# A change to a kernel

A Trainium2 kernel in raw Bass. Each change is traced through the code before it is run; then its result is given, and at the end why.

## The inputs

From the reference program:

~~~python
D_MODEL = 1024
BATCH = 1
SEQ = 256
DEPTH = 2
MIX_WIDTH = D_MODEL
CONV_CH = MIX_WIDTH // 2
CONV_GROUPS = 8
CONV_K = 31
DIFF_WIDTH = MIX_WIDTH - CONV_CH
HEAD_DIM = 64
N_DIFF_HEADS = DIFF_WIDTH // (2 * HEAD_DIM)
D_FF = 2816
NUM_BUCKETS = 32
MAX_DISTANCE = 128
BLOCK_Q = 128
EPS = 1e-6
IN_COLS = 2 * CONV_CH + 3 * DIFF_WIDTH
CHUNK = 64
N_MIXERS = 2
N_A_LAYERS = (DEPTH + 1) // 2
N_B_LAYERS = DEPTH // 2
RET_HEADS = 4
RET_QK_DIM = D_MODEL // RET_HEADS
RET_V_DIM = 2 * RET_QK_DIM
RET_V_WIDTH = RET_HEADS * RET_V_DIM
RET_IN_WIDTH = 2 * D_MODEL + 2 * RET_V_WIDTH
ROPE_BASE = 10000.0
SGU_BLOCK = 128
SGU_GROUPS = 8
SGU_FFN = 6 * D_MODEL
SGU_HALF = SGU_FFN // 2
SGU_GROUP_DIM = SGU_HALF // SGU_GROUPS
PEER_HEADS = 8
PEER_NKEYS = 128
PEER_EXPERTS = PEER_NKEYS * PEER_NKEYS
PEER_KEY_DIM = 256
PEER_HALF = PEER_KEY_DIM // 2
PEER_TOPK = 16
PEER_TOKEN_BLOCK = 128
_drawn_inputs = setup_inputs
def setup_inputs(seed=0):
    out = dict(first_inputs(seed))
    for name, value in second_inputs(seed + 1).items():
        if name != "x":
            out[name + "_2"] = value
    return out
def setup_inputs(seed=0):
    import zlib
    import numpy as np
    out = dict(_drawn_inputs(seed))
    spreads = {}
    factors = {'ffn1_norm': 3.404,
     'conv_norm': 10.678,
     'q_norm': 4.033,
     'k_norm': 4.764,
     'subln_norm': 3.705,
     'ffn2_norm': 4.675,
     'norm_mix_2': 2.771,
     'norm_ffn_2': 23.808,
     'sgu_b_in_2': 8.0,
     'sgu_ln_g_2': 27.723,
     'sgu_ln_b_2': 64.0,
     'sgu_b_s_2': 11.794}
    for name, (base, spread) in spreads.items():
        noise = np.random.default_rng([zlib.crc32(name.encode()), seed]).standard_normal(out[name].shape)
        drawn = base * np.exp(spread * noise) if base else spread * noise
        out[name] = __import__('jax').numpy.asarray(drawn.astype(out[name].dtype))
    for name, factor in factors.items():
        out[name] = (out[name] * factor).astype(out[name].dtype)
    return out
~~~

## The kernel

This version passes the check below. Parts that the changes do not touch are left out, as marked.

~~~python
import math
import numpy as np
import concourse.bass as bass
from concourse import mybir
from contextlib import ExitStack
FP = mybir.dt.float32
FR = mybir.dt.float32r
HF = mybir.dt.float16
U32 = mybir.dt.uint32
I32 = mybir.dt.int32
ALU = mybir.AluOpType
ACT = mybir.ActivationFunctionType
X = mybir.AxisListType.X
T = 256
D = 1024
KT = 8
L = 2
EPS = 1e-6
BLK = 8
UNIT = BLK * 128
NRAW = 3
NPAIR = 4
NEG = -1e30
NRING = 38
NLATE = 5
COLS = {}
def _col(name, n):
    at = sum(c for _, c in COLS.values())
    COLS[name] = (at, n)
# ... lines 30 to 41 left out
NCOL = sum(c for _, c in COLS.values())
class Queue:
    def __init__(self, sem):
        self.sem, self.count, self.items, self.seen = sem, 0, [], {}
    def wait(self, *tokens):
        for t in tokens:
            if t is None:
                continue
            if isinstance(t, list):
                self.wait(*t)
                continue
            sem, value = t
            if self.seen.get(id(sem), 0) < value:
                self.seen[id(sem)] = value
                self.items.append(lambda e, sem=sem, value=value: e.wait_ge(sem, value))
    def do(self, fn, after=(), mark=True):
        self.wait(*after)
        if not mark:
            self.items.append(fn)
            return None
        self.count += 1
        self.items.append(lambda e: fn(e).then_inc(self.sem, 1))
        return (self.sem, self.count)
    def dma(self, dst, src, sem, value, after=()):
        self.wait(*after)
        self.items.append(lambda e: e.dma_start(dst, src).then_inc(sem, 16))
        return (sem, value)
    def emit(self, e):
        for item in self.items:
            item(e)
class Slots:
    def __init__(self, bufs):
        self.bufs, self.at, self.tokens = bufs, -1, [[] for _ in bufs]
    def take(self):
        self.at = (self.at + 1) % len(self.bufs)
        return self.at, self.bufs[self.at], self.tokens[self.at]
    def free(self, i, *tokens):
        self.tokens[i] = list(tokens)
def build(nc, a, out):
    ctx = ExitStack()
    with ctx:
        def sb(name, shape, dt=FP):
            return ctx.enter_context(nc.sbuf_tensor(name, shape, dt))[:]
        def sem(name):
            return ctx.enter_context(nc.semaphore(name))
# ... lines 87 to 93 left out
        ones = sb("ones", [128, 128])
# ... lines 95 to 98 left out
        epsc = sb("epsc", [128, 2])
# ... lines 100 to 107 left out
        NA = 29000
        arena_at = (nc.sbuf_base + 31) // 32 * 32
        sb("arena", [128, NA])
        def place(at, *shape, dt=FP):
            n = int(np.prod(shape))
            assert at % 8 == 0 and at + (n if dt is not HF else (n + 1) // 2) <= NA
            v = nc.alloc_sbuf_tensor_at(f"at{at}_{nc.next_id()}", [128, n], dt, offset=arena_at + 4 * at)[:]
            if len(shape) > 1:
                names = "abcd"[:len(shape)]
                v = v.rearrange(f"p ({' '.join(names)}) -> p {' '.join(names)}",
                                **{k: s for k, s in zip(names[1:], shape[1:])})
            return v
        psum = [ctx.enter_context(nc.psum_tensor(f"ps{i}", [128, 512], FP))[:] for i in range(8)]
        scratch = nc.dram_tensor("bias_rows", (4, 384), FP, kind="Internal").ap()
        def col(name, l=0):
            c, n = COLS[(name, l)]
            return cols[:, c:c + n]
        A_BIAS = NA - 4 * 384
        class Carve:
            def __init__(self):
                self.at = 0
            def __call__(self, *shape, dt=FP):
                v = place(self.at, *shape, dt=dt)
                n = int(np.prod(shape))
                self.at += (n if dt is not HF else (n + 1) // 2) + 7 & ~7
                return v
        order = []
        def add(src, n, lo="v", n0=0):
            for i in range(n0, n0 + n):
                order.append((src[i], lo))
# ... lines 138 to 154 left out
        def add_peer(l):
            for n in range(8):
                add(a["peer_q"][l], 1, "p", n)
                if n >= 1:
                    add(a["peer_u"][l], 1, "p", n - 1)
            add(a["peer_u"][l], NRING // 2 - 7, "p", 7)
            for n in range(64):
                add(a["peer_v"][l], 1, "v", n)
                if n + NRING // 2 < 64:
                    add(a["peer_u"][l], 1, "p", n + NRING // 2)
# ... lines 165 to 175 left out
        def fetch(k, after):
            if k < len(order):
                t_raw[k] = sp.dma(raw_t[:, k % NRAW, :], order[k][0], raw_sems[k % NRAW], 16 * (k // NRAW + 1), after=after)
        class Stream:
            def __init__(self):
                self.chunk, self.half = 0, 0
                self.ready, self.n_split, self.n_used = [], 0, 0
                self.pair_free = [[] for _ in range(NPAIR)]
# ... lines 184 to 205 left out
            def next(self, src):
                while self.n_split - self.n_used < NPAIR and self.chunk < len(order):
                    self.split()
                self.n_used += 1
                hi, low, t, i, at = self.ready.pop(0)
                assert at.tensor.name == src.tensor.name and at.offset == src.offset, (at, src)
                return hi, low, t, i
            def free(self, i, tok):
                self.pair_free[i] = [tok]
        stream = Stream()
        class Blocks:
            def __init__(self, src, n=0):
                self.src, self.n, self.k = src, 2 * n, BLK
            def take(self):
                if self.k == BLK:
                    self.hi, self.lo, self.tok, self.slot = stream.next(self.src[self.n // 2])
                    self.n += 1
                    self.k = 0
                c = slice(self.k * 128, (self.k + 1) * 128)
                self.k += 1
                return self.hi[:, c], self.lo[:, c], self.tok
            def used(self, tok):
                if self.k == BLK:
                    stream.free(self.slot, tok)
            def last(self):
                return self.k == BLK
        banks = Slots(psum[0:6])
        sum_bank = psum[7]
        conv_bank = psum[6]
        def mm(o, lhs, rhs, start, stop, after=(), mark=False, loose=False):
            return pe.do(lambda e: e.matmul(o, lhs, rhs, start=start, stop=stop, **({"skip_group_check": True} if loose else {})),
                         after=after, mark=mark)
        def mm3(o, lhs, rhs, start, stop, after=(), mark=False, loose=False):
            mm(o, lhs[0], rhs[0], start, False, after=after, loose=loose)
            mm(o, lhs[0], rhs[1], False, False, loose=loose)
            return mm(o, lhs[1], rhs[0], False, stop, mark=mark, loose=loose)
        def project(blocks, o, rhs, rhs_toks, after=()):
            n = len(rhs)
            for k in range(n):
                hi, lo, tok = blocks.take()
                last = k == n - 1 or blocks.last()
                t = mm3(o, (hi, lo), rhs[k], k == 0, k == n - 1, after=[tok, rhs_toks[k], *(after if k == 0 else ())], mark=last)
                blocks.used(t)
            return t
        def project_rows(src, n, cols_done, t_h):
            vb = [banks.take() for _ in range(2)]
            for u in range(4):
                hi, lo, tok, slot = stream.next(src[2 * n + u // 2])
                for tt in range(2):
                    ts_ = slice(tt * 128, (tt + 1) * 128)
                    for k in range(2):
                        kk = 2 * u + k
                        c = slice(k * 512, (k + 1) * 512)
                        t = mm3(vb[tt][1], (hh_[:, kk, ts_], hl_[:, kk, ts_]), (hi[:, c], lo[:, c]), kk == 0, kk == 7,
                                after=[tok, t_h[kk], *(vb[tt][2] if kk == 0 else ())], mark=k == 1)
                    if u == 3:
                        banks.free(vb[tt][0], cols_done(tt, vb[tt][1], t))
                stream.free(slot, t)
        def split(hi, lo, src, after, after_hi=()):
            t = act.do(lambda e: e.activation(hi, src, ACT.Copy), after=[*after, *after_hi])
            return dve.do(lambda e: e.tensor_tensor(lo, src, hi.bitcast(FP), ALU.subtract), after=[t])
# ... lines 267 to 280 left out
        t_io = dve.do(lambda e: e.tensor_copy(iota16, iof[:, 128:144]))
        act.wait(t_cols, t_x, t_eps)
        dve.wait(t_cols, t_x, t_eps)
        pe.wait(t_ones, t_id, t_half, t_x)
        pool.wait(t_cols)
        t_lams = [None]
        def lambdas():
            t = dve.do(lambda e: e.tensor_tensor(lam[:, 0:4], col("lam_q"), col("lam_k"), ALU.mult))
            bi, b, fr = banks.take()
            t = mm(b[:, 0:4], ones, lam[:, 0:4], True, True, after=[t, *fr], mark=True)
            t = act.do(lambda e, b=b: e.activation(lam[:, 4:8], b[:, 0:4], ACT.Exp), after=[t])
            banks.free(bi, t)
            t = dve.do(lambda e: e.tensor_tensor(lam[:, 8:10], lam[:, 6:8], lam[:, 4:6], ALU.subtract), after=[t])
            for l in range(L):
                li = 0.8 - 0.6 * math.exp(-0.3 * l)
                dve.do(lambda e, l=l, li=li: e.tensor_scalar(lam[:, 10 + l:11 + l], lam[:, 8 + l:9 + l], -li, None, ALU.add), after=[t])
                t_lams[0] = dve.do(lambda e, l=l, li=li: e.tensor_scalar(subg[:, l:l + 1], col("subln_norm", l), 1.0 - li, None, ALU.mult))
# ... lines 298 to 300 left out
        def rstd(r, bank_ap, t_sum, width, after=()):
            t1 = act.do(lambda e: e.activation(r, bank_ap, ACT.Sqrt, scale=1.0 / width, bias=epsc[:, 0:1]),
                        after=[t_sum, *after])
            return dve.do(lambda e: e.reciprocal(r, r), after=[t1]), t1
        state = {"sq": [[], []], "rr": [], "tmp": [[t_io], [], []], "sum_free": [], "conv_free": []}
        def square(m, tok):
            j = m % 2
            return act.do(lambda e: e.activation(sq[:, j, :], x[:, m, :], ACT.Square), after=[tok, *state["sq"][j]])
        def sum_square(m, tok, first, last):
            j = m % 2
            t = mm(sum_bank[:, 0:T], ones, sq[:, j, :], first, last, after=[tok, *(state["sum_free"] if first else ())], mark=True)
            state["sq"][j] = [t]
            if last:
                state["sum"] = t
        def norm(src_toks, gains, shifts=None, dst=None):
            t_r, t_b = rstd(rr, sum_bank[:, 0:T], state["sum"], D, after=state["rr"])
            state["sum_free"] = [t_b]
            toks, t_hi = [], {}
            def lower(m):
                o = tmp_h[:, m % 3, :]
                t = dve.do(lambda e: e.tensor_tensor(hl_[:, m, :], o, hh_[:, m, :].bitcast(FP), ALU.subtract), after=[t_hi[m]])
                state["tmp"][m % 3] = [t]
                toks.append(t)
            for m in range(KT):
                o = tmp_h[:, m % 3, :] if dst is None else dst[:, m, :]
                t = dve.do(lambda e, m=m, o=o: e.scalar_tensor_tensor(o, x[:, m, :], gains[:, m:m + 1], rr, ALU.mult, ALU.mult),
                           after=[t_r, src_toks[m], *(state["tmp"][m % 3] if dst is None else ())])
                state["rr"] = [t]
                if dst is not None:
                    toks.append(t)
                    continue
                if shifts is not None:
                    t = act.do(lambda e, m=m, o=o: e.activation(o, o, ACT.Identity, bias=shifts[:, m:m + 1]), after=[t])
                t_hi[m] = act.do(lambda e, m=m, o=o: e.activation(hh_[:, m, :], o, ACT.Copy), after=[t])
                if m >= 1:
                    lower(m - 1)
            if dst is None:
                lower(KT - 1)
            return toks
        def add_out(blocks, rhs, rhs_toks, t_x, scale):
            toks = []
            for m in range(KT):
# ... lines 343 to 380 left out
        bias = place(A_BIAS, 4, 384)
# ... lines 382 to 392 left out
        def bias_rows():
            bi, b, fr = banks.take()
            t = mm(b[0:4, 0:384], relb, oh, True, True, after=[t_rb, t_oh, *fr], mark=True)
            t = dve.do(lambda e: e.tensor_copy(brow, b[0:4, 0:384]), after=[t])
            banks.free(bi, t)
            t = pool.dma(scratch, brow, s_bi, 16, after=[t])
            for hh in range(4):
                t_b[0] = pool.dma(skew[:, hh * 256:(hh + 1) * 256],
                                  bass.AP(tensor=scratch.tensor, offset=hh * 384, ap=[[1, 128], [1, 256]]), s_bl, 16 * (hh + 1), after=[t])
        def bias_tiles():
            for g in range(2):
                bi, b, fr = banks.take()
                t = mm(b, anti, skew[:, g * 512:(g + 1) * 512], True, True, after=[t_an, t_b[0], *fr], mark=True)
                b3 = b.rearrange("p (h c) -> p h c", h=2)
                dve.do(lambda e, g=g, b3=b3: e.tensor_copy(bias[:, 2 * g:2 * g + 2, 128:384], b3), after=[t], mark=False)
                t_b[1] = dve.do(lambda e, g=g, b3=b3: e.tensor_copy(bias[:, 2 * g:2 * g + 2, 0:128], b3[:, :, 128:256]))
                banks.free(bi, t_b[1])
        def mixer(l, t_x):
# ... lines 411 to 430 left out
            win = Blocks(a["w_in"][l])
            dve.wait(*arena_free[0])
            act.wait(*arena_free[0])
            pool.wait(*arena_free[0])
            t_pad = dve.do(lambda e: e.memset(u[:, :, 0:30], 0.0))
            cw = col("conv_w", l)
# ... lines 437 to 439 left out
            def tap(k, i):
                return cw[:, k * 4 + i:k * 4 + i + 1]
            def conv_dve(k):
                if k == 0:
                    t_y[0] = dve.do(lambda e: e.tensor_scalar(y[:, 0, :], u[:, 0, 0:T], tap(0, 0), cb[:, 0:1], ALU.mult, ALU.add),
                                    after=[t_u[0], t_pad])
                else:
                    t_y[0] = dve.do(lambda e: e.scalar_tensor_tensor(y[:, 0, :], u[:, 0, k:k + T], tap(k, 0), y[:, 0, :], ALU.mult, ALU.add),
                                    after=[t_y[0]])
            t_dg = [[] for _ in range(4)]
            def conv_pe(n):
                i, k, j = 1 + n // 31, n % 31, n % 4
                t = act.do(lambda e: e.activation(diag[j], ident, ACT.Copy, scale=tap(k, i)), after=t_dg[j])
                t = mm(conv_bank[:, 0:T], diag[j], u[:, i, k:k + T], k == 0, k == 30,
                       after=[t, t_u[i], t_pad, *(state["conv_free"] if k == 0 else ())], mark=True)
                t_dg[j] = [t]
                if k == 30:
                    t_y[i] = act.do(lambda e: e.activation(y[:, i, :], conv_bank[:, 0:T], ACT.Identity, bias=cb[:, i:i + 1]), after=[t])
                    state["conv_free"] = [t_y[i]]
            todo_dve, todo_pe = list(range(31)), list(range(62))
            def fill(n_dve, n_pe):
                for k in todo_dve[:n_dve]:
                    conv_dve(k)
                for k in todo_pe[:n_pe]:
                    conv_pe(k)
                del todo_dve[:n_dve], todo_pe[:n_pe]
            def conv_pool():
                i = 3
                for k in range(31):
                    if k == 0:
                        t_y[i] = pool.do(lambda e: e.tensor_scalar(y[:, i, :], u[:, i, 0:T], tap(0, i), cb[:, i:i + 1], ALU.mult, ALU.add),
                                         after=[t_u[i], t_pad])
                    else:
                        j = k % 2
                        t = pool.do(lambda e, k=k, j=j: e.tensor_scalar(ytmp[:, j, :], u[:, i, k:k + T], tap(k, i), None, ALU.mult),
                                    after=[t_y[i]])
                        t_y[i] = pool.do(lambda e, j=j: e.tensor_tensor(y[:, i, :], y[:, i, :], ytmp[:, j, :], ALU.add), after=[t])
            def glu(i):
                bi, b, fr = banks.take()
                project(win, b[:, 0:T], hk, t_h, after=fr)
                t = project(win, b[:, T:2 * T], hk, t_h)
                j = i % 2
                t1 = act.do(lambda e: e.activation(sg[j], b[:, T:2 * T], ACT.Sigmoid), after=[t, *t_sg[j]])
                t2 = dve.do(lambda e: e.tensor_tensor(u[:, i, 30:286], sg[j], b[:, 0:T], ALU.mult), after=[t1])
                t_sg[j] = [t2]
                banks.free(bi, t2)
                t_u.append(t2)
            qkb, t_qk = {}, [None] * 4
            def qk_project(i):
                bi, b, fr = banks.take()
                project(win, b[:, 0:T], hk, t_h, after=fr)
                t = project(win, b[:, T:2 * T], hk, t_h)
                sqj = sqa[i].rearrange("p a b -> p (a b)")
                qkb[i] = (bi, b, act.do(lambda e: e.activation(sqj, b, ACT.Square), after=[t]))
# ... lines 494 to 509 left out
            def v_done(tt, b, t):
                t2 = act.do(lambda e: e.activation(v[:, tt, :], b, ACT.Copy), after=[t])
                t_v.append(t2)
                return t2
# ... lines 514 to 532 left out
            def combine(hh):
                c, acj, sj = hh * 4, ac[hh], s[hh]
                t = dve.do(lambda e: e.reciprocal(den[:, c:c + 4], den[:, c:c + 4]), after=[t_e[hh]])
                t = dve.do(lambda e: e.tensor_scalar(den[:, c + 2:c + 4], den[:, c + 2:c + 4], lam[:, 10 + l:11 + l], None, ALU.mult), after=[t, t_lams[0]])
                dve.do(lambda e: e.tensor_scalar(acj[:, 0:128], sj[:, 0, 0:128], den[:, c:c + 1], None, ALU.mult), after=[t], mark=False)
                t = dve.do(lambda e: e.tensor_scalar(acj[:, 128:384], sj[:, 0, 128:384], den[:, c + 1:c + 2], None, ALU.mult))
                dve.do(lambda e: e.scalar_tensor_tensor(acj[:, 0:128], sj[:, 1, 0:128], den[:, c + 2:c + 3], acj[:, 0:128], ALU.mult, ALU.add), after=[t], mark=False)
                t_comb[hh] = dve.do(lambda e: e.scalar_tensor_tensor(acj[:, 128:384], sj[:, 1, 128:384], den[:, c + 3:c + 4], acj[:, 128:384], ALU.mult, ALU.add))
            t_aT, t_tr, ob = [[], []], [None] * 4, {}
            def turn(hh):
                bi, b, fr = banks.take()
                pe.wait(t_comb[hh], *fr)
                for z in range(3):
                    t = pe.do(lambda e, z=z: e.transpose(b[:, z * 128:(z + 1) * 128], ac[hh][:, z * 128:(z + 1) * 128], ident), mark=z == 2)
                t_tr[hh] = act.do(lambda e: e.activation(aT[hh % 2], b[:, 0:384], ACT.Copy), after=[t, *t_aT[hh % 2]])
                banks.free(bi, t_tr[hh])
            def attend(hh):
                bi, b, fr = banks.take()
                aTj = aT[hh % 2]
                mm(b[:, 0:T], v[:, 0, hh * 128:(hh + 1) * 128], aTj[:, 0:256], True, False, after=[t_tr[hh], *t_v, *fr])
                t = mm(b[:, 128:T], v[:, 1, hh * 128:(hh + 1) * 128], aTj[:, 256:384], False, True, mark=True)
                t_aT[hh % 2] = [t]
                t1 = act.do(lambda e: e.activation(sqa[hh][:, 0, :], b[:, 0:T], ACT.Square), after=[t, *t_sqa[hh]])
                ob[hh] = (bi, b, t1)
# ... lines 557 to 624 left out
        def modulation(l):
            t = dve.do(lambda e: e.tensor_tensor(mod[:, l, :], mod[:, l, :], col("ada_b_2", l), ALU.add), after=[stream.t_ada])
            for w, (name, c) in enumerate((("norm_mix_2", 8), ("norm_ffn_2", 32))):
                t2 = dve.do(lambda e, w=w, name=name, c=c: e.scalar_tensor_tensor(
                    gs[:, l, 8 * w:8 * w + 8], mod[:, l, c:c + 8], 1.0, col(name, l), ALU.add, ALU.mult), after=[t])
            return t2
        A_TRI = A_BIAS - D - 3 * T
# ... lines 632 to 634 left out
        def rotary_table():
# ... lines 636 to 646 left out
            MAGIC = 12582912.0
# ... lines 648 to 660 left out
        def retention(t_x, t_mod):
# ... lines 662 to 674 left out
            fr0 = list(arena_free[0])
            dve.wait(*fr0)
            act.wait(*fr0)
            t_tri, t_d = t_ret["tri"], t_ret["dm"]
            cs = tri[:, 0:2, :]
# ... lines 680 to 700 left out
                def v_done(tt, b, t, c=c):
                    t2 = act.do(lambda e: e.activation(v[:, tt, c * 512:(c + 1) * 512], b, ACT.Copy), after=[t])
                    t_v.append(t2)
                    return t2
# ... lines 705 to 708 left out
            def gate(n):
                bi, b, fr = banks.take()
                project(wg, b[:, 0:T], hk, t_h, after=fr)
                t = project(wg, b[:, T:2 * T], hk, t_h)
                t = act.do(lambda e: e.activation(sg[:, 2 * n:2 * n + 2, :].rearrange("p a b -> p (a b)"), b, ACT.Silu), after=[t])
                banks.free(bi, t)
                t_g.append(t)
            def scores(hh):
                bi, b, fr = banks.take()
                for kk in range(2):
                    mm(b[:, 0:T], k_[hh][:, kk, 0:128], q[hh][:, kk, :], kk == 0, kk == 1, after=[t_q[hh], *fr])
                for kk in range(2):
                    t = mm(b[:, T:384], k_[hh][:, kk, 128:256], q[hh][:, kk, 128:256], kk == 0, kk == 1, mark=kk == 1)
                t_pw[hh] = dve.do(lambda e: e.tensor_tensor(pw[hh], b[:, 0:384], dm[:, hh, :], ALU.mult), after=[t, t_d])
                banks.free(bi, t_pw[hh])
            def attend(hh):
                yb[hh] = []
                for e2 in range(2):
                    bi, b, fr = banks.take()
                    for z in range(2):
                        c = hh * 512 + (2 * e2 + z) * 128
                        mm(b[:, z * T:(z + 1) * T], v[:, 0, c:c + 128], pw[hh][:, 0:T], True, False, after=[t_pw[hh], *t_v, *fr])
                        t2 = mm(b[:, z * T + 128:(z + 1) * T], v[:, 1, c:c + 128], pw[hh][:, T:384], False, True, mark=z == 1)
                    j = 2 * (hh % 2) + e2
                    t3 = act.do(lambda e, b=b, j=j: e.activation(sqa[j].rearrange("p a b -> p (a b)"), b, ACT.Square), after=[t2, *t_sqa[j]])
                    yb[hh].append((bi, b, t3))
            def finish(hh):
                b2i, b2, fr2 = banks.take()
                for z in range(4):
                    j = 2 * (hh % 2) + z // 2
                    t4 = mm(b2[:, 0:T], ones, sqa[j][:, z % 2, :], z == 0, z == 3, after=[yb[hh][z // 2][2], *(fr2 if z == 0 else ())], mark=z == 3)
                t_sqa[2 * (hh % 2)] = t_sqa[2 * (hh % 2) + 1] = [t4]
                r = rs_[hh % 2]
# ... lines 742 to 744 left out
                for e2 in range(2):
                    o = 4 * hh + 2 * e2
                    tj = tmp[e2][:, 0]
                    t5s.append(dve.do(lambda e, o=o, tj=tj: e.tensor_tensor(tj, sg[:, o:o + 2, :], r.unsqueeze(1).broadcast_to([128, 2, T]), ALU.mult),
                                      after=[t_r, t_g[2 * hh + e2], *t_tmp[e2]]))
                t_rs[hh % 2] = [t5s[-1]]
# ... lines 751 to 760 left out
            for n in range(8):
# ... lines 762 to 764 left out
                if n % 2 == 1:
                    attend(n // 2)
                if n % 2 == 0 and n >= 2:
                    finish(n // 2 - 1)
            finish(3)
            t_x = add_out(Blocks(a["ret_out"]), [(cat_hi[:, i, :], cat_lo[:, i, :]) for i in range(16)], t_cat, t_x, mod[:, 0, 16:24])
            arena_free[0] = [t_x[-1]]
            return t_x
        def sgu(t_x):
            carve = Carve()
            u = carve(24, T)
            z_hi = place(0, 24, T, dt=FR)
            v_at = carve.at
            v = carve(2, 3072)
            z_lo = place(v_at, 2, 3072, dt=FR)
            wsT = carve(8, 128)
            bs = carve(8, 128)
            bin_ = carve(3072)
            rs = carve(8, 128)
            tb = carve(24, 128)
            zt = [carve(T) for _ in range(3)]
            st = carve(32)
            junk = carve(512)
            fr0 = list(arena_free[0])
            dve.wait(*fr0)
            act.wait(*fr0)
            t_ws = act.dma(wsT, a["sgu_w_s"], sem("s_ws"), 16, after=fr0)
            t_bs = act.dma(bs.rearrange("p a b -> p (a b)"), a["sgu_b_s"].partition_broadcast(128), sem("s_bs"), 16)
            t_bv = act.dma(bin_, a["sgu_b_v"].partition_broadcast(128), sem("s_bv"), 16)
            t_h = norm(t_x, gs[:, 1, 0:8], shifts=mod[:, 1, 0:8])
            t_vv = []
            for c in range(6):
                def v_done(tt, b, t, c=c):
                    sl = v[:, tt, c * 512:(c + 1) * 512]
                    t2 = dve.do(lambda e: e.tensor_tensor(sl, b, bin_[:, c * 512:(c + 1) * 512], ALU.add), after=[t, t_bv])
                    o = tt * 6 + c
                    t_vv.append(act.do(lambda e: e.activation(sl, sl, ACT.Gelu_apprx_tanh, accum_out=st[:, o:o + 1]), after=[t2]))
                    return t2
                project_rows(a["sgu_v"], c, v_done, t_h)
            t_v = t_vv[-1]
            t_vn = []
            for tt in range(2):
                mu = st[:, 12 + tt:13 + tt]
                t = dve.do(lambda e, tt=tt, mu=mu: e.tensor_reduce(mu, st[:, tt * 6:tt * 6 + 6], X, ALU.add), after=[t_v])
                t = dve.do(lambda e, mu=mu: e.tensor_scalar(mu, mu, -1.0 / 3072, None, ALU.mult), after=[t])
                for c in range(6):
                    t1 = act.do(lambda e, tt=tt, c=c, mu=mu: e.activation(junk, v[:, tt, c * 512:(c + 1) * 512], ACT.Square, bias=mu,
                                                                         accum_out=st[:, 16 + tt * 6 + c:17 + tt * 6 + c]), after=[t] + ([t1] if c else []))
                rv = st[:, 28 + tt:29 + tt]
                t = dve.do(lambda e, tt=tt, rv=rv: e.tensor_reduce(rv, st[:, 16 + tt * 6:22 + tt * 6], X, ALU.add), after=[t1])
                t = act.do(lambda e, rv=rv: e.activation(rv, rv, ACT.Sqrt, scale=1.0 / 3072, bias=epsc[:, 0:1]), after=[t])
                t = dve.do(lambda e, rv=rv: e.reciprocal(rv, rv), after=[t])
                t = dve.do(lambda e, tt=tt, rv=rv, mu=mu: e.tensor_scalar(v[:, tt, :], v[:, tt, :], mu, rv, ALU.add, ALU.mult), after=[t])
                t_vn.append(t)
            t_ws = dve.do(lambda e: e.memset(wsT[64:128, :, 0:64], 0.0), after=[t_ws])
            for g in range(2):
                bi, b, fr = banks.take()
                t = mm(b, ones, wsT.rearrange("p a b -> p (a b)")[:, g * 512:(g + 1) * 512], True, True, after=[t_ws, *fr], mark=True)
                t = dve.do(lambda e, g=g, b=b: e.tensor_copy(rs.rearrange("p a b -> p (a b)")[:, g * 512:(g + 1) * 512], b), after=[t])
                banks.free(bi, t)
            for c in range(24):
                t_tb = dve.do(lambda e, c=c: e.scalar_tensor_tensor(tb[:, c, :], rs[:, c // 3, :], col("sgu_ln_b_2")[:, c:c + 1], bs[:, c // 3, :], ALU.mult, ALU.add),
                              after=[t, t_bs])
            wu = Blocks(a["sgu_u"])
            t_u, t_z, t_zt = [], [], [[], [], []]
            def u_tiles(n):
                bi, b, fr = banks.take()
                project(wu, b[:, 0:T], hk, t_h, after=fr)
                t = project(wu, b[:, T:2 * T], hk, t_h)
                for z in range(2):
                    t1 = act.do(lambda e, z=z: e.activation(u[:, 2 * n + z, :], b[:, z * T:(z + 1) * T], ACT.Gelu_apprx_tanh,
                                                            bias=col("sgu_b_in_2")[:, 2 * n + z:2 * n + z + 1]), after=[t])
                banks.free(bi, t1)
                t_u.extend([t1, t1])
            def z_tiles(n):
                two, tz = (2 * n, 2 * n + 1), {}
                for c in two:
                    bi, b, fr = banks.take()
                    for bb in range(2):
                        t = mm(b[:, bb * 128:(bb + 1) * 128], v[:, bb, c * 128:(c + 1) * 128], wsT[:, c // 3, :], True, True,
                               after=[t_vn[bb], *fr], mark=bb == 1)
                    j = c % 3
                    tz[c] = dve.do(lambda e, c=c, j=j, b=b: e.scalar_tensor_tensor(
                        zt[j].rearrange("p (a b) -> p a b", a=2), b[:, 0:T].rearrange("p (a b) -> p a b", a=2), col("sgu_ln_g_2")[:, c:c + 1],
                        tb[:, c, :].unsqueeze(1).broadcast_to([128, 2, 128]), ALU.mult, ALU.add), after=[t, t_tb, *t_zt[j]])
                    banks.free(bi, tz[c])
                for c in two:
                    j = c % 3
                    tz[c] = dve.do(lambda e, c=c, j=j: e.tensor_tensor(zt[j], zt[j], u[:, c, :], ALU.mult), after=[tz[c], t_u[c]])
                for c in two:
                    tz[c] = act.do(lambda e, c=c: e.activation(z_hi[:, c, :], zt[c % 3], ACT.Copy), after=[tz[c]])
                for c in two:
                    j = c % 3
                    t = dve.do(lambda e, c=c, j=j: e.tensor_tensor(z_lo[:, :, c * 128:(c + 1) * 128], zt[j].rearrange("p (a b) -> p a b", a=2),
                                                                   z_hi[:, c, :].bitcast(FP).rearrange("p (a b) -> p a b", a=2), ALU.subtract), after=[tz[c]])
                    t_zt[j] = [t]
                    t_z.append(t)
            for n in range(12):
                u_tiles(n)
                if n >= 5:
                    z_tiles(n - 5)
            for n in range(7, 12):
                z_tiles(n)
            t_x = add_out(Blocks(a["sgu_out"]), [(z_hi[:, c, :].rearrange("p (a b) -> p a b", a=2), z_lo[:, :, c * 128:(c + 1) * 128]) for c in range(24)], t_z, t_x, mod[:, 1, 16:24])
            arena_free[0] = [t_x[-1]]
            return t_x
        s_keys = sem("s_keys")
        def peer(l, t_x):
            fr0 = list(arena_free[0])
            NI = 32
            carve = Carve()
            G = [carve(NI // 2, T) for _ in range(3)]
            scratch_end = carve.at
            R = carve(NRING, T)
            p_hi = [carve(T, dt=FR) for _ in range(4)]
            p_lo = [carve(T, dt=FR) for _ in range(4)]
            jT = carve(T, dt=HF)
            iT = carve(T, dt=HF)
            gp = carve(2, T, dt=HF)
            iot = carve(128, 16, dt=HF)
            Bh = [carve(128, 16, dt=HF) for _ in range(2)]
            eqA = carve(NI, 16, dt=HF)
            Ah = [carve(2, NI, 16, dt=HF) for _ in range(2)]
            carve = Carve()
            keys = carve(16, 128)
            S = [carve(2, 2, 128) for _ in range(2)]
            S2 = [carve(2, 2, 128) for _ in range(2)]
# ... lines 892 to 906 left out
            assert carve.at <= scratch_end, carve.at
            dve.wait(*fr0)
            act.wait(*fr0)
            t_keys = act.dma(keys, a["peer_keys"][l].rearrange("p (a b) -> p a b", a=16), s_keys, 16 * (l + 1), after=fr0)
            t_ioa = dve.do(lambda e: e.tensor_copy(ioa, iota16.unsqueeze(2).broadcast_to([128, 16, 128])))
            t_iot = dve.do(lambda e: e.tensor_copy(iot, iota.unsqueeze(2).broadcast_to([128, 128, 16])))
            t_h = norm(t_x, gs[:, l, 8:16], shifts=mod[:, l, 24:32])
            wq = Blocks(a["peer_q"][l])
            ub, gb, qb = Slots(psum[0:2]), Slots(psum[2:4]), Slots(psum[4:7])
            for k in range(2):
                ub.free(k, *banks.tokens[k])
                gb.free(k, *banks.tokens[2 + k])
                qb.free(k, *banks.tokens[4 + k])
            qb.free(2, *state["conv_free"])
# ... lines 921 to 923 left out
            def u_pair(n):
                bi, b, fr = ub.take()
                project(wu, b[:, 0:T], hk, t_h, after=fr)
                t = project(wu, b[:, T:2 * T], hk, t_h)
                i = (2 * n) % NRING
                t = act.do(lambda e: e.activation(R[:, i:i + 2, :].rearrange("p a b -> p (a b)"), b, ACT.Gelu_apprx_tanh),
                           after=[t, *t_R[i]])
                ub.free(bi, t)
                t_act[n] = t
            BIG = -3.0e38
            t_q, t_s = [[], []], [[], []]
            n_u = 0
            for n in range(8):
                j = n % 2
                bi, b, fr = qb.take()
                project(wq, b[:, 0:T], hk, t_h, after=fr)
                t = project(wq, b[:, T:2 * T], hk, t_h)
                t = act.do(lambda e, j=j, b=b: e.activation(qT[j].rearrange("p a b -> p (a b)"), b, ACT.Copy), after=[t, *t_q[j]])
                qb.free(bi, t)
                bi, b, fr = qb.take()
# ... lines 944 to 967 left out
                def flat(v, tt):
                    return v[:, tt].rearrange("p z c -> p (z c)")
# ... lines 970 to 986 left out
            for tt in range(2):
# ... lines 988 to 993 left out
                for which in range(2):
                    posf = pos[tt].rearrange("p h k -> p (h k)")
                    if which == 0:
                        t = dve.do(lambda e, posf=posf: e.tensor_scalar(pa, posf, 4, None, ALU.logical_shift_right), after=[t_pos])
                    else:
                        t = dve.do(lambda e, posf=posf: e.tensor_scalar(pa, posf, 15, None, ALU.bitwise_and), after=[t])
                    t = dve.do(lambda e: e.tensor_copy(paf, pa.rearrange("p (h k) -> p k h", h=8)), after=[t])
# ... lines 1001 to 1007 left out
                    if which == 0:
                        t2 = dve.do(lambda e: e.reciprocal(sm[:, 8:16], sm[:, 0:8]), after=[t2])
                t2 = dve.do(lambda e, gx=gx: e.tensor_tensor(gx[:, 2, :].rearrange("p (k h) -> p h k", h=8), gx8,
                                                             sm[:, 8:16].unsqueeze(2).broadcast_to([128, 8, 16]), ALU.mult), after=[t2])
                t_prev = [t2]
                t_g.append([t, t2])
            for n in range(n_u, NRING // 2 - NLATE):
                u_pair(n)
            for tt in range(2):
                bi, b, fr = gb.take()
                for w in range(3):
                    t = pe.do(lambda e, w=w, b=b, tt=tt: e.transpose(b[:, w * 128:(w + 1) * 128], gt[tt][:, w, :], ident),
                              after=[*t_g[tt], *fr], mark=w == 2)
                sl = slice(tt * 128, (tt + 1) * 128)
                act.do(lambda e, b=b, sl=sl: e.activation(iT[:, sl], b[:, 0:128], ACT.Copy), after=[t])
                act.do(lambda e, b=b, sl=sl: e.activation(jT[:, sl], b[:, 128:256], ACT.Copy))
                t = act.do(lambda e, b=b, sl=sl: e.activation(gT[:, sl], b[:, 256:384], ACT.Copy, scale=32768.0))
                gb.free(bi, t)
            t = dve.do(lambda e: e.tensor_copy(gp[:, 0, :], gT), after=[t])
            t = dve.do(lambda e: e.tensor_tensor(r1, gT, gp[:, 0, :], ALU.subtract), after=[t])
            t_gp = dve.do(lambda e: e.tensor_copy(gp[:, 1, :], r1), after=[t])
            t_bh, t_ah = [[], []], [[], []]
            t_Gfree = [[t_gp] for _ in range(3)]
            t_G = {}
            eq_tok = [[]]
            built = {}
            def g_onehots(qt, gg):
                j = gg % 2
                t0 = gg * 16
                dve.do(lambda e: e.tensor_tensor(Bh[j], jT[:, t0:t0 + 16].unsqueeze(1).broadcast_to([128, 128, 16]), iot, ALU.is_equal),
                       after=[t_gp, t_iot, *t_bh[j]], mark=False)
                t = dve.do(lambda e: e.tensor_tensor(eqA, iT[:, t0:t0 + 16].unsqueeze(1).broadcast_to([128, NI, 16]),
                                                     iot[:, qt * NI:(qt + 1) * NI, :], ALU.is_equal),
                           after=[*eq_tok[0], *t_ah[j]])
                for w in range(2):
                    t1 = dve.do(lambda e, w=w: e.tensor_tensor(Ah[j][:, w], eqA, gp[:, w, t0:t0 + 16].unsqueeze(1).broadcast_to([128, NI, 16]), ALU.mult),
                                after=[t])
                eq_tok[0] = [t1]
                built[qt, gg] = t1
            def g_products(qt, gg):
                j = gg % 2
                t0 = gg * 16
                bi, b, fr = gb.take()
                pe.wait(built[qt, gg], *fr)
                for k in range(16):
                    for w in range(2):
                        t = mm(b[:, k * NI:(k + 1) * NI], Bh[j][:, :, k], Ah[j][:, w, :, k], w == 0, w == 1, mark=(k == 15 and w == 1))
                t_bh[j] = t_ah[j] = [t]
                b3 = b.rearrange("p (t z i) -> p z i t", z=2, i=NI // 2)
                for z in range(2):
                    g = (2 * qt + z) % 3
                    t2 = act.do(lambda e, z=z, g=g: e.activation(G[g][:, :, t0:t0 + 16], b3[:, z], ACT.Copy, scale=1.0 / 32768),
                                after=[t, *t_Gfree[g]])
                    t_G[2 * qt + z] = t2
                gb.free(bi, t2)
            g_onehots(0, 0)
            late = list(range(NRING // 2 - NLATE, NRING // 2))
            for gg in range(16):
                if gg < 15:
                    g_onehots(0, gg + 1)
                if late and gg % 2 == 0:
                    u_pair(late.pop(0))
                g_products(0, gg)
            for n in late:
                u_pair(n)
            acc = psum[4:8]
            NP = 64
            t_p = [[] for _ in range(4)]
            t_ps = {}
            def products(n):
                ir, half, i = (2 * n) % NRING, (2 * n) // 16, (2 * n) % 16
                t = dve.do(lambda e: e.tensor_tensor(R[:, ir:ir + 2, :], R[:, ir:ir + 2, :], G[half % 3][:, i:i + 2, :], ALU.mult),
                           after=[t_act[n], t_G[half]])
                if i == 14:
                    t_Gfree[half % 3] = [t]
                for e2 in range(2):
                    k4 = (2 * n + e2) % 4
                    t_ps[2 * n + e2] = split(p_hi[k4], p_lo[k4], R[:, ir + e2, :], [t, *t_p[k4]])
                t_R[ir] = [t_ps[2 * n + 1]]
            products(0)
            for n in range(NP):
                qt, w16 = n // 16, n % 16
                build = qt < 3 and w16 >= 8
                if build and w16 == 8:
                    g_onehots(qt + 1, 0)
                if n + 1 < NP and not (build and w16 == 15):
                    products(n + 1)
                for e2 in range(2):
                    if build:
                        gg = 2 * (w16 - 8) + e2
                        if gg < 15:
                            g_onehots(qt + 1, gg + 1)
                        g_products(qt + 1, gg)
                    k4 = (2 * n + e2) % 4
                    w_hi, w_lo, tok, slot = stream.next(a["peer_v"][l][n])
                    last = n == NP - 1 and e2 == 1
                    for m in range(8):
                        c = slice(m * 128, (m + 1) * 128)
                        t = mm3(acc[m // 2][:, (m % 2) * T:(m % 2 + 1) * T], (w_hi[:, c], w_lo[:, c]), (p_hi[k4], p_lo[k4]),
                                n == 0 and e2 == 0 and m % 2 == 0, last,
                                after=[tok, t_ps[2 * n + e2], *(acc_free if n == 0 else ())], mark=m == 7, loose=True)
                    t_acc = t
                    stream.free(slot, t)
                    t_p[k4] = [t]
                if build and w16 == 15:
                    products(n + 1)
                if n + NRING // 2 < NP:
                    u_pair(n + NRING // 2)
            toks, mine = [None] * KT, []
            for m in (6, 7, 0, 1, 2, 3, 4, 5):
                toks[m] = dve.do(lambda e, m=m: e.scalar_tensor_tensor(x[:, m, :], acc[m // 2][:, (m % 2) * T:(m % 2 + 1) * T], mod[:, l, 40 + m:41 + m],
                                                                       x[:, m, :], ALU.mult, ALU.add), after=[t_acc, t_x[m]])
                mine.append(m)
            state["sum_free"] = [toks[7]]
            for n, m in enumerate(mine):
                sum_square(m, square(m, toks[m]), n == 0, n == KT - 1)
            for k in range(2):
                banks.free(k, *ub.tokens[k])
                banks.free(2 + k, *gb.tokens[k])
                banks.free(4 + k, toks[5])
            state["conv_free"] = [toks[5]]
# ... lines 1129 to 1134 left out
        for l in range(L):
            t_xs = ffn(l, "ffn1", t_xs, {2: bias_rows, 6: lambdas, 12: bias_tiles} if l == 0 else {})
            t_xs = mixer(l, t_xs)
            t_xs = ffn(l, "ffn2", t_xs, {4: rotary_table} if l == 1 else {})
        for l in range(L):
            t_mod = modulation(l)
        act.wait(t_mod)
        dve.wait(t_mod)
        t_xs = retention(t_xs, t_mod)
        t_xs = peer(0, t_xs)
        t_xs = sgu(t_xs)
        t_xs = peer(1, t_xs)
        fin = place(0, KT, T)
        dve.wait(*arena_free[0])
        t_o = norm(t_xs, col("norm_final_2"), dst=fin)
        s_out = sem("s_out")
        for m in range(KT):
            t = sp.dma(out[:, m, :], fin[:, m, :], s_out, 16 * (m + 1), after=[t_o[m]])
        sp.wait(t, (s_bi, 16))
        block = ctx.enter_context(nc.Block())
        @block.sync
        def _(e):
            sp.emit(e)
        @block.scalar
        def _(e):
            act.emit(e)
        @block.vector
        def _(e):
            dve.emit(e)
        @block.gpsimd
        def _(e):
            pool.emit(e)
        @block.tensor
        def _(e):
            pe.emit(e)
def _bucket(n):
    nf = np.maximum(n, 1).astype(np.float32)
    large = 16 + (np.log(nf / np.float32(16)).astype(np.float32) / np.float32(math.log(128 / 16)) * np.float32(16)).astype(np.int32)
    return np.where(n < 16, n, np.minimum(large, 31))
def kernel(**inputs):
# ... lines 1175 to 1180 left out
    def blocks(w):
        K, M = w.shape
        t = w.reshape(K // 128, 128, M // 128, 128).transpose(2, 0, 1, 3).reshape(-1, 2 * BLK, 128, 128)
        return _np.ascontiguousarray(t.transpose(0, 2, 1, 3)).reshape(-1, 128, 2048)
    def mix(*ws):
        K = ws[0].shape[0]
        t = _np.stack([w.reshape(K, -1, 128) for w in ws], axis=2)
        return t.reshape(K, -1)
    def rows(w):
        n = w.shape[1] // 512
        t = w.reshape(2, 4, 128, n, 512).transpose(3, 0, 2, 1, 4)
        return _np.ascontiguousarray(t).reshape(2 * n, 128, 2048)
    def colv(w):
        return w.reshape(-1, 128).T
    A = {}
    A["x"] = _np.ascontiguousarray(v["x"].reshape(T, KT, 128).transpose(2, 1, 0))
    cols = _np.zeros((128, NCOL), f4)
    def put(name, l, arr):
        c, n = COLS[(name, l)]
        cols[:arr.shape[0], c:c + n] = arr
# ... lines 1201 to 1219 left out
    A["iota"] = _np.tile(_np.concatenate([_np.arange(128), _np.arange(16)]).astype(f4), (128, 1))
# ... lines 1221 to 1266 left out
    for name, arr in A.items():
        arrays[f"in_{name}"] = arr
        aps[name] = nc.dram_tensor(f"in_{name}", arr.shape, _mybir.dt.from_np(arr.dtype), kind="ExternalInput").ap()
    out = nc.dram_tensor("out_0", (128, KT, T), _mybir.dt.float32, kind="ExternalOutput").ap()
# ... lines 1271 to 1275 left out
~~~

## The check

Each version is built for the chip and then run in the instruction-level simulator with its race detector on. The run must end, and the outputs must be finite and agree with the reference within bounds. A version can fail by a data race, a semaphore race, a deadlock, NaN or inf, wrong values, a read of memory that it has not written, or a refusal by the build. The simulator fills memory that was never written with NaN and refuses most reads of bytes that still belong to an earlier tile. The race detector takes semaphore waits and drains, with what follows from them, as order. Queue order serves between TensorE's matmuls and transposes, except in the row-tile case below; on another engine it does not order a compute instruction's write after an earlier compute instruction's read, whatever the distance. It also counts as data races, when nothing orders them, two engines on one PSUM bank and 32-partition quadrant, reads included; two matmuls from different row tiles of one tiling mode into one bank and quadrant; and two Pool instructions in which different Q7 cores both read or both write the same 16 partitions, the cores being counted from each operand's start partition. A wait on an engine's compute instruction covers its earlier compute instructions. Most reads of SBUF or PSUM bytes last written under another tensor's name are refused, padding included.

## Change 1, to the kernel above

~~~diff
--- before.py
+++ after.py
@@ -792,6 +792,15 @@
             t_bs = act.dma(bs.rearrange("p a b -> p (a b)"), a["sgu_b_s"].partition_broadcast(128), sem("s_bs"), 16)
             t_bv = act.dma(bin_, a["sgu_b_v"].partition_broadcast(128), sem("s_bv"), 16)
             t_h = norm(t_x, gs[:, 1, 0:8], shifts=mod[:, 1, 0:8])
+            t_ws = dve.do(lambda e: e.memset(wsT[64:128, :, 0:64], 0.0), after=[t_ws])
+            for g in range(2):
+                bi, b, fr = banks.take()
+                t = mm(b, ones, wsT.rearrange("p a b -> p (a b)")[:, g * 512:(g + 1) * 512], True, True, after=[t_ws, *fr], mark=True)
+                t = dve.do(lambda e, g=g, b=b: e.tensor_copy(rs.rearrange("p a b -> p (a b)")[:, g * 512:(g + 1) * 512], b), after=[t])
+                banks.free(bi, t)
+            for c in range(24):
+                t_tb = dve.do(lambda e, c=c: e.scalar_tensor_tensor(tb[:, c, :], rs[:, c // 3, :], col("sgu_ln_b_2")[:, c:c + 1], bs[:, c // 3, :], ALU.mult, ALU.add),
+                              after=[t, t_bs])
             t_vv = []
             for c in range(6):
                 def v_done(tt, b, t, c=c):
@@ -801,30 +810,25 @@
                     t_vv.append(act.do(lambda e: e.activation(sl, sl, ACT.Gelu_apprx_tanh, accum_out=st[:, o:o + 1]), after=[t2]))
                     return t2
                 project_rows(a["sgu_v"], c, v_done, t_h)
-            t_v = t_vv[-1]
-            t_vn = []
-            for tt in range(2):
-                mu = st[:, 12 + tt:13 + tt]
-                t = dve.do(lambda e, tt=tt, mu=mu: e.tensor_reduce(mu, st[:, tt * 6:tt * 6 + 6], X, ALU.add), after=[t_v])
-                t = dve.do(lambda e, mu=mu: e.tensor_scalar(mu, mu, -1.0 / 3072, None, ALU.mult), after=[t])
-                for c in range(6):
-                    t1 = act.do(lambda e, tt=tt, c=c, mu=mu: e.activation(junk, v[:, tt, c * 512:(c + 1) * 512], ACT.Square, bias=mu,
-                                                                         accum_out=st[:, 16 + tt * 6 + c:17 + tt * 6 + c]), after=[t] + ([t1] if c else []))
-                rv = st[:, 28 + tt:29 + tt]
-                t = dve.do(lambda e, tt=tt, rv=rv: e.tensor_reduce(rv, st[:, 16 + tt * 6:22 + tt * 6], X, ALU.add), after=[t1])
-                t = act.do(lambda e, rv=rv: e.activation(rv, rv, ACT.Sqrt, scale=1.0 / 3072, bias=epsc[:, 0:1]), after=[t])
-                t = dve.do(lambda e, rv=rv: e.reciprocal(rv, rv), after=[t])
-                t = dve.do(lambda e, tt=tt, rv=rv, mu=mu: e.tensor_scalar(v[:, tt, :], v[:, tt, :], mu, rv, ALU.add, ALU.mult), after=[t])
-                t_vn.append(t)
-            t_ws = dve.do(lambda e: e.memset(wsT[64:128, :, 0:64], 0.0), after=[t_ws])
-            for g in range(2):
-                bi, b, fr = banks.take()
-                t = mm(b, ones, wsT.rearrange("p a b -> p (a b)")[:, g * 512:(g + 1) * 512], True, True, after=[t_ws, *fr], mark=True)
-                t = dve.do(lambda e, g=g, b=b: e.tensor_copy(rs.rearrange("p a b -> p (a b)")[:, g * 512:(g + 1) * 512], b), after=[t])
-                banks.free(bi, t)
-            for c in range(24):
-                t_tb = dve.do(lambda e, c=c: e.scalar_tensor_tensor(tb[:, c, :], rs[:, c // 3, :], col("sgu_ln_b_2")[:, c:c + 1], bs[:, c // 3, :], ALU.mult, ALU.add),
-                              after=[t, t_bs])
+            t_vn, t_mu = [None, None], [None, None]
+            t_v, t_sq = t_vv[-1], [None]
+            def ln_mean():
+                for tt in range(2):
+                    mu = st[:, 12 + tt:13 + tt]
+                    t = dve.do(lambda e, tt=tt, mu=mu: e.tensor_reduce(mu, st[:, tt * 6:tt * 6 + 6], X, ALU.add), after=[t_v])
+                    t_mu[tt] = dve.do(lambda e, mu=mu: e.tensor_scalar(mu, mu, -1.0 / 3072, None, ALU.mult), after=[t])
+            def ln_squares(n):
+                tt, c = n // 6, n % 6
+                t_sq[0] = act.do(lambda e: e.activation(junk, v[:, tt, c * 512:(c + 1) * 512], ACT.Square, bias=st[:, 12 + tt:13 + tt],
+                                                        accum_out=st[:, 16 + n:17 + n]), after=[t_mu[tt]] + ([t_sq[0]] if n else []))
+            def ln_scale(tt):
+                mu, rv = st[:, 12 + tt:13 + tt], st[:, 28 + tt:29 + tt]
+                t = dve.do(lambda e: e.tensor_reduce(rv, st[:, 16 + tt * 6:22 + tt * 6], X, ALU.add), after=[t_sq[0]])
+                t = act.do(lambda e: e.activation(rv, rv, ACT.Sqrt, scale=1.0 / 3072, bias=epsc[:, 0:1]), after=[t])
+                t = dve.do(lambda e: e.reciprocal(rv, rv), after=[t])
+                for c in range(3):
+                    sl = v[:, tt, c * 1024:(c + 1) * 1024]
+                    t_vn[tt] = dve.do(lambda e, sl=sl: e.tensor_scalar(sl, sl, mu, rv, ALU.add, ALU.mult), after=[t])
             wu = Blocks(a["sgu_u"])
             t_u, t_z, t_zt = [], [], [[], [], []]
             def u_tiles(n):
@@ -859,8 +863,14 @@
                                                                    z_hi[:, c, :].bitcast(FP).rearrange("p (a b) -> p a b", a=2), ALU.subtract), after=[tz[c]])
                     t_zt[j] = [t]
                     t_z.append(t)
+            ln_mean()
             for n in range(12):
                 u_tiles(n)
+                if n < 4:
+                    for k in range(3):
+                        ln_squares(3 * n + k)
+                if n in (1, 3):
+                    ln_scale(n // 2)
                 if n >= 5:
                     z_tiles(n - 5)
             for n in range(7, 12):
@@ -1046,20 +1056,23 @@
                 built[qt, gg] = t1
             def g_products(qt, gg):
                 j = gg % 2
-                t0 = gg * 16
-                bi, b, fr = gb.take()
-                pe.wait(built[qt, gg], *fr)
-                for k in range(16):
-                    for w in range(2):
-                        t = mm(b[:, k * NI:(k + 1) * NI], Bh[j][:, :, k], Ah[j][:, w, :, k], w == 0, w == 1, mark=(k == 15 and w == 1))
+                pe.wait(built[qt, gg])
+                for h in range(2):
+                    t0 = gg * 16 + h * 8
+                    bi, b, fr = gb.take()
+                    pe.wait(*fr)
+                    for k in range(8):
+                        t = mm(b[:, k * 2 * NI:(k + 1) * 2 * NI], Bh[j][:, :, 8 * h + k], Ah[j][:, :, :, 8 * h + k], True, True, mark=k == 7)
+                    b5 = b.rearrange("p (t w z i) -> p w z i t", w=2, z=2, i=NI // 2)
+                    for z in range(2):
+                        g = (2 * qt + z) % 3
+                        t1 = act.do(lambda e, z=z, g=g, b5=b5, t0=t0: e.activation(G[g][:, :, t0:t0 + 8], b5[:, 0, z], ACT.Copy), after=[t, *t_Gfree[g]])
+                    for z in range(2):
+                        g = (2 * qt + z) % 3
+                        t2 = dve.do(lambda e, z=z, g=g, b5=b5, t0=t0: e.tensor_tensor(G[g][:, :, t0:t0 + 8], G[g][:, :, t0:t0 + 8], b5[:, 1, z], ALU.add), after=[t1])
+                        t_G[2 * qt + z] = t2
+                    gb.free(bi, t2)
                 t_bh[j] = t_ah[j] = [t]
-                b3 = b.rearrange("p (t z i) -> p z i t", z=2, i=NI // 2)
-                for z in range(2):
-                    g = (2 * qt + z) % 3
-                    t2 = act.do(lambda e, z=z, g=g: e.activation(G[g][:, :, t0:t0 + 16], b3[:, z], ACT.Copy, scale=1.0 / 32768),
-                                after=[t, *t_Gfree[g]])
-                    t_G[2 * qt + z] = t2
-                gb.free(bi, t2)
             g_onehots(0, 0)
             late = list(range(NRING // 2 - NLATE, NRING // 2))
             for gg in range(16):
@@ -1076,7 +1089,7 @@
             t_ps = {}
             def products(n):
                 ir, half, i = (2 * n) % NRING, (2 * n) // 16, (2 * n) % 16
-                t = dve.do(lambda e: e.tensor_tensor(R[:, ir:ir + 2, :], R[:, ir:ir + 2, :], G[half % 3][:, i:i + 2, :], ALU.mult),
+                t = dve.do(lambda e: e.scalar_tensor_tensor(R[:, ir:ir + 2, :], G[half % 3][:, i:i + 2, :], 1.0 / 32768, R[:, ir:ir + 2, :], ALU.mult, ALU.mult),
                            after=[t_act[n], t_G[half]])
                 if i == 14:
                     t_Gfree[half % 3] = [t]
~~~

### Trace

1. The diff by hunk.
- Hunk 1, `sgu`: the `wsT` memset, the row sums into `rs` (two takes from `banks`) and the 24 writes of `tb` move from after the layer norm to just after `norm`.
- Hunk 2, `sgu`: the layer norm is split into `ln_mean`, `ln_squares(n)` and `ln_scale(tt)`, over `st`, `junk` and `v`. The scaling of `v` becomes three 1024-wide pieces.
- Hunk 3, `sgu`: these calls are placed among `u_tiles(0..3)`.
- Hunk 4, `peer`: `g_products` takes two `gb` banks per group of 16 tokens. The fp16 high and low parts land in separate columns, ScalarE copies one part to `G`, and VectorE adds the other.
- Hunk 5: `products` applies 1/32768 through `scalar_tensor_tensor`.

2. Hunk 1, bytes and earlier tenants. The carve gives `u` at 0, `v` at 6144, `wsT` 12288, `bs` 13312, `bin_` 14336, `rs` 17408, `tb` 18432, `zt` 21504. In `peer`, `R` spans 12288 to 22016, so `rs` and `tb` lie on old `R` bytes. Can the earlier writes meet a late reader of `R`? The last accesses to `R` are the two instructions of `split`, whose token `t_ps` the last `mm3` waits on. `t_acc` is then waited on by the `x` updates, which feed `square`, `sum_square` and the `rstd` in `norm`. VectorE waits on that `reciprocal` before it multiplies, so everything after `norm` on VectorE is behind all of `R`'s readers.

3. Hunk 1, data. The memset waits on the DMA token, `after=[t_ws]`, and rebinds `t_ws`. The matmul with `ones` waits on the memset, the `rs` copy on the matmul. Group 0 fills `rs` columns 0-511 and group 1 fills 512-1023. The `tb` writes wait on the second copy, which covers the first, and on `t_bs`. All of `rs` is written under its own name before `tb` reads it. PE later reads `wsT` in `z_tiles` without a wait on `t_ws`, but PE already waited on it for the row sums. The two bank takes carry `*fr` and are freed with the copy. Nothing is lost by the move.

4. Hunk 2, the mean. `t_v = t_vv[-1]` is the Gelu of c=5, tt=1, the last of twelve on ScalarE, so waiting for it covers all of `st[:, 0:12]` and all of `v`. `ln_mean` reduces columns 0-5 to column 12 and 6-11 to column 13, waits on its own reduce, then scales. `t_mu[0]` and `t_mu[1]` are both set before any `ln_squares` call.

5. Hunks 2 and 3, the squares by trip. n=0: squares 0, 1, 2 write `st` 16-18. n=1: squares 3-5 write 19-21, then `ln_scale(0)` waits on `t_sq[0]`, which is square 5, and reduces 16-21 to column 28. n=2: squares 6-8, with tt=1. n=3: squares 9-11, then `ln_scale(1)` reduces 22-27 to column 29. Every square waits on the previous one, so `junk` has no unordered rewrite. `v` was written by ScalarE and is read by ScalarE; the order goes Gelu, `t_v`, VectorE mean, `t_mu`, Square.

6. Does the scaling collide with a Square still reading `v`? `ln_scale(0)` writes `v[:, 0, :]`, whose Square readers 0-5 ended before the reduce began. Squares 6-8 read `v[:, 1, :]` only. `ln_scale(1)` follows square 11. The pieces 0-1023, 1024-2047, 2048-3071 cover the 3072 columns. `t_vn[tt]` is the third piece and covers the other two. In-function locals `mu` and `rv` belong to one call, and `sl=sl` is bound per trip, so no closure reads a later value.

7. First use of scaled `v`: `z_tiles(0)` at n=5, after `ln_scale(1)` at n=3, so `t_vn[0]` and `t_vn[1]` are both tokens, not `None`. `z_lo` overwrites `v` bytes for column block c only after that block's matmuls, through the `tz[c]` chain. No square or scale remains at that point to read `z_lo` bytes under the name of `v`. `z_hi` shares bytes with `u`, which the norm pieces do not touch.

8. Hunk 4, the matmuls. For h=0, k=0..7 output columns are `k * 64` to `k * 64 + 64`; the last ends at 512, one bank of fp32. Stationary `Bh[j][:, :, 8h+k]` is 128 by 128; moving `Ah[j][:, :, :, 8h+k]` is 128 by 2 by 32, 64 elements, steps 512 and 16. Does a three-dimensional moving operand with a flat output work? The counts match, and the operand is a start address with element steps along the partition, which is how the Trainium skill describes an SBUF operand. `add_out` in `sgu` already receives three-dimensional right operands, though its output is left out.

9. Accumulation. Each matmul has start and stop set and is alone in its columns. The Trainium skill's PSUM page says `first_mm` clears bits over the whole bank, not data, so the eight outputs stand. The old accumulation of w=0 and w=1 is gone and is replaced by the VectorE add.

10. Layout. `"p (t w z i) -> p w z i t"` with w=2, z=2, i=16 leaves t=8. Column k*64 + w*32 + z*16 + i agrees with moving order (w, then NI = z*16+i). `b5[:, 0, z]` is 128 by 16 by 8 and `G[g][:, :, t0:t0+8]` the same. For gg=15, h=1, t0 is 248 and ends at 256.

11. PSUM order. ScalarE reads part 0 of the bank for z=0 and z=1; VectorE's adds wait on `t1`, the second copy, so the two engines never read the bank together. Each add has one PSUM input, which VectorE allows. `gb.free(bi, t2)` names the second add, behind both copies. The next half uses the other of `psum[2:4]`; the third returns to the first bank and PE waits on `*fr`.

12. `G` reuse. In qt=0 with w16 at least 8, the build writes halves 2 and 3, slots 2 and 0. Slot 0 held half 0, last read by `products(7)`, issued at n=6, whose token is in `t_Gfree[0]`. ScalarE waits on it before the copy; the VectorE add comes after that copy. In qt=1, halves 4 and 5 go to slots 1 and 2, last read by `products(15)` (half 1) and `products(23)` (half 2), while half 3 in slot 0 is being consumed. `products` waits on `t_G[half]`, now a VectorE token on its own semaphore, for gg=15, h=1; earlier adds are covered.

13. One-hot reuse: `t_bh[j] = t_ah[j] = [t]` is set after both halves, `t` being the marked k=7 of h=1. Rewriting `Bh[j]` therefore waits on all sixteen matmuls.

14. Deadlock? Each new wait names a token made earlier in emission order: add on copy, copy on matmul, matmul on `built` or a previous add. For gg=1, PE waits on adds of gg=0, which precede `g_onehots(0, 2)` on VectorE. No edge points forward, in `sgu` either.

15. Hunk 5, values. The form is (in0 op0 scalar) op1 in1: `G` times 1/32768 times `R`. The ScalarE copies drop the scale, so it is applied once. High plus low is summed in fp32, and powers of two cost nothing. The gate scaled by 32768 stays in the fp16 range exactly as `gp` was before. Output equals in1 element by element, as the old in-place multiply did.

16. Weighing. No fault was found. The riskiest new access is the VectorE add reading a bank that ScalarE also reads; `after=[t1]` closes it and `gb.free(bi, t2)` closes the reuse. The remaining doubt is the builder's view of the three-dimensional moving operand against a flat output. The forecast is a pass.

Verdict before the run: it passes the check (chance of passing: 87 in 100).

### Result

The version passed the check.

## Why change 1 passed

A near version failed with a data race:

~~~text
PsumBankConflict: PSUM bank conflict (core 0): DVE READ(ps2) and the earlier Activation READ(ps2) both use PSUM bank 2, partitions 0-31, and nothing orders them: the earlier instruction is Activation instruction #1098 and engine DVE is only synchronized with Activation instructions through #1097.
Prior Instruction I-3791 : ACT Activation out=[dt.float32@at4096_291_292_set:[[4096, 128], [256, 16], [1, 8]]] in=[dt.float32@ps2_set+16:[[512, 128], [1, 16], [64, 8]], 0, 1, 0] func=ActivationFunctionType.Copy  update:S[s_act]++1
[cut]
~~~

From that version to this one:

~~~diff
--- before.py
+++ after.py
@@ -1068,4 +1068,6 @@
                         g = (2 * qt + z) % 3
                         t1 = act.do(lambda e, z=z, g=g, b5=b5, t0=t0: e.activation(G[g][:, :, t0:t0 + 8], b5[:, 0, z], ACT.Copy), after=[t, *t_Gfree[g]])
+                    for z in range(2):
+                        g = (2 * qt + z) % 3
                         t2 = dve.do(lambda e, z=z, g=g, b5=b5, t0=t0: e.tensor_tensor(G[g][:, :, t0:t0 + 8], G[g][:, :, t0:t0 + 8], b5[:, 1, z], ALU.add), after=[t1])
                         t_G[2 * qt + z] = t2
~~~

The riskiest place is `g_products`. Each half now drains one PSUM bank with two engines: ScalarE copies `b5[:, 0, z]` and VectorE adds `b5[:, 1, z]`. Their columns are disjoint, but it is the same bank and the same partitions.

The kernel keeps the two apart with its two `for z in range(2):` loops. Both copies are emitted first, so `t1` is the z=1 copy when either add takes `after=[t1]`. That wait covers the z=0 copy too. `gb.free(bi, t2)` then holds PE off until both adds are done.

The near version had a single loop, so the z=0 add waited only on the z=0 copy while the z=1 copy could still be reading. The message shows this: the prior instruction I-3791 reads `ps2_set+16`, which is w=0, z=1, and VectorE is synchronized with Activation only through #1097, while the copy is #1098. The DVE instruction is not printed; it is likely the z=0 add.

The deciding rule is that two engines may not use one PSUM bank and quadrant unordered, reads included. The message applies it. The Trainium skill's PSUM page states it for the chip as well, with reads against reads at disjoint columns counted.

Before the change only ScalarE read these banks in `g_products`, so no such pair existed there.

The trace in hindsight. The forecast was right. Step 11 decided it: it saw that `t1` is the second copy and that "the two engines never read the bank together", which is exactly what the near version lacks. The recount agrees: 8 matmuls of 64 columns fill 512, and the last token offset of 248 plus 8 ends at 256. Step 8 left the three-dimensional moving operand against a flat output as a doubt, leaning in part on the left-out `add_out`; the pass settles it for this builder and simulator. A chip was not run.

To carry over. When a PSUM bank that one engine drained is split between ScalarE and VectorE, check that the first read of the later engine waits on the last read of the other, since disjoint columns of one bank and quadrant still conflict.
